# A change to a kernel

A Trainium2 kernel in raw Bass. Each change is traced through the code before it is run; then its result is given, and at the end why.

## The inputs

From the reference program:

~~~python
D_MODEL = 1024
BATCH = 1
SEQ = 512
DEPTH = 2
HEAD_DIM = 64
N_HEADS_SB = 4
N_HEADS_FOX = 4
DIL_PATTERNS = ((128, 1), (512, 4), (2048, 16))
N_HEADS_PER_DIL = 4
N_HEADS_DIL = N_HEADS_PER_DIL * len(DIL_PATTERNS)
N_HEADS_MEM = 4
N_MEM = 256
N_BRANCH = 4
Q_BLOCK = 128
ROPE_THETA = 10000.0
EPS = 1e-6
NEG_BIG = -1e4
W_SB = N_HEADS_SB * HEAD_DIM
W_FOX = N_HEADS_FOX * HEAD_DIM
W_DILQKV = N_HEADS_DIL * HEAD_DIM
W_DIL = N_HEADS_PER_DIL * HEAD_DIM
W_MEM = N_HEADS_MEM * HEAD_DIM
IN_SPLITS = (W_SB,) * 4 + (W_FOX,) * 4 + (N_HEADS_FOX,) + (W_DILQKV,) * 3 + (W_DIL, W_MEM, W_MEM, N_BRANCH * D_MODEL)
D_IN = 4 * W_SB + 4 * W_FOX + N_HEADS_FOX + 3 * W_DILQKV + W_DIL + 2 * W_MEM + N_BRANCH * D_MODEL
kernel_name = 'hybrid_sb_fox_dilated_mem_gated'
F32 = jnp.float32
_drawn_inputs = setup_inputs
def setup_inputs(seed: int = 0) -> dict:
    key = jax.random.key(seed)
    ks = jax.random.split(key, 13)
    def nrm(k, shape, fan_in):
        return jax.random.normal(k, shape, F32) * fan_in ** -0.5
    return {
        'x': jax.random.normal(ks[0], (BATCH, SEQ, D_MODEL), F32),
        'mem': jax.random.normal(ks[1], (BATCH, N_MEM, D_MODEL), F32),
        'ln_gain': 1.0 + 0.02 * jax.random.normal(ks[2], (DEPTH, D_MODEL), F32),
        'mem_ln_gain': 1.0 + 0.02 * jax.random.normal(ks[3], (DEPTH, D_MODEL), F32),
        'qk_gain': 1.0 + 0.02 * jax.random.normal(ks[4], (DEPTH, 6, HEAD_DIM), F32),
        'w_in': nrm(ks[5], (DEPTH, D_MODEL, D_IN), D_MODEL),
        'b_forget': jax.random.uniform(ks[6], (DEPTH, N_HEADS_FOX), F32, 2.0, 6.0),
        'w_mem_kv': nrm(ks[7], (DEPTH, D_MODEL, 2 * W_MEM), D_MODEL),
        'w_br_sb': nrm(ks[8], (DEPTH, W_SB, D_MODEL), W_SB),
        'w_br_fox': nrm(ks[9], (DEPTH, W_FOX, D_MODEL), W_FOX),
        'w_br_dil': nrm(ks[10], (DEPTH, W_DIL, D_MODEL), W_DIL),
        'w_br_mem': nrm(ks[11], (DEPTH, W_MEM, D_MODEL), W_MEM),
        'w_out': nrm(ks[12], (DEPTH, D_MODEL, D_MODEL), D_MODEL),
    }
def setup_inputs(seed=0):
    import zlib
    import numpy as np
    out = dict(_drawn_inputs(seed))
    spreads = {}
    factors = {'ln_gain': 5.208, 'mem_ln_gain': 8.0, 'qk_gain': 8.0}
    for name, (base, spread) in spreads.items():
        noise = np.random.default_rng([zlib.crc32(name.encode()), seed]).standard_normal(out[name].shape)
        drawn = base * np.exp(spread * noise) if base else spread * noise
        out[name] = __import__('jax').numpy.asarray(drawn.astype(out[name].dtype))
    for name, factor in factors.items():
        out[name] = (out[name] * factor).astype(out[name].dtype)
    return out
~~~

## The kernel

This version passes the check below. Parts that the changes do not touch are left out, as marked.

~~~python
from contextlib import ExitStack
import concourse.bass as bass
import numpy as np
from concourse import mybir
P = 128
D = 1024
S = 512
MEM = 256
DEPTH = 2
KT = D // P
HALF = KT // 2
TT = S // P
HD = 64
NH = 4
NG = 3
STRIDE = 4
ROPE_THETA = 10000.0
EPS = 1e-6
NEG = -1e30
EXP_CAP = 1e19
RAW_SLOTS = 4
SPLIT_SLOTS = 4
P_SLOTS = 3
ROOM = 5
F32 = mybir.dt.float32
F32R = mybir.dt.float32r
ALU = mybir.AluOpType
ACT = mybir.ActivationFunctionType
AX = mybir.AxisListType
DIL, SB, MM, FOX = "dil", "sb", "mem", "fox"
BRANCHES = (DIL, SB, MM, FOX)
W = NH * HD
COLS = {
# ... lines 34 to 39 left out
D_IN = GATE0 + 4 * D
GATE_ORDER = {SB: 0, FOX: 1, DIL: 2, MM: 3}
GAIN = {(FOX, "q"): 0, (FOX, "k"): 1, (DIL, "q"): 2, (DIL, "k"): 3, (MM, "q"): 4, (MM, "k"): 5}
N_ATT = {DIL: (4, 4), MM: (2, 2), FOX: (3, 4)}
class Tile:
    def __init__(self, kind, branch, idx):
        self.kind, self.branch, self.idx = kind, branch, idx
        self.items = []
        self.n = 0
        self.width = MEM if kind in ("mk", "mv") else S
    @property
    def normed(self):
        return self.kind == "mk" or (self.kind in "qk" and self.branch != SB)
    @property
    def rope(self):
        return self.kind in "qk" and self.branch == DIL
    @property
    def raw(self):
        return self.kind not in ("g", "y", "o")
def plan_layer():
    steps, tiles, stream = [], [], []
    def add(kind, *args):
        steps.append((kind, *args))
    def source(t):
        if t.kind in ("mk", "mv"):
            return [("kv", h, (t.idx + 2 * (t.kind == "mv")) * P) for h in range(2)]
        if t.kind == "g":
            return [("in", h, GATE0 + GATE_ORDER[t.branch] * D + t.idx * P) for h in range(2)]
        if t.kind == "y":
            return [(t.branch, 0, t.idx * P)]
        if t.kind == "o":
            return [("out", h, t.idx * P) for h in range(2)]
        return [("in", h, COLS[t.branch][t.kind] + t.idx * P) for h in range(2)]
    def source_tiles(item):
        return 2 if stream[item][0] in BRANCHES else HALF
    def new(kind, branch=None, idx=0):
        t = Tile(kind, branch, idx)
        t.n = len(tiles)
        for s in source(t):
            t.items.append(len(stream))
            stream.append(s)
        tiles.append(t)
        return t
    def scores(b):
        if b == SB:
            order = [(p, j, e) for p in range(2) for j in reversed(range(TT)) for e in range(2)]
            for s in range(len(order) + 4):
                for kind, lag in (("sb_z", 0), ("sb_sum", 3), ("sb_pv", 4), ("sb_plus", 1), ("sb_soft", 0)):
                    if 0 <= s - lag < len(order):
                        yield (kind, *order[s - lag])
                if s >= 4 and order[s - 4][1:] == (0, 1):
                    yield ("pair", b, order[s - 4][0])
            return
        rows, cols = N_ATT[b]
        for h in range(NH):
            for c in range(rows):
                yield ("row", b, h, c)
        yield from [("room",)] * ROOM
        yield ("max", b)
        yield from [("room",)] * ROOM
        order = [(h, c) for h in range(NH) for c in range(cols)]
        later = []
        for s in range(len(order) + 2):
            if s < len(order):
                yield ("col", b, *order[s])
            if later:
                yield later.pop(0)
            if s >= 2:
                yield ("pv", b, *order[s - 2])
                h, c = order[s - 2]
                if c == cols - 1:
                    yield ("fin", b, h)
                    later += [("inv", b, h), ("fin2", b, h)]
                    if h % 2:
                        later.append(("pair", b, h // 2))
        yield from later
    last = [None, None]
    def dense(group, others=()):
        others = list(others)
        places = sum(source_tiles(n) for t in group for n in t.items)
        done = given = 0
        for t in group:
            for h, item in enumerate(t.items):
                add("split", item + SPLIT_SLOTS - 1)
                for i in range(source_tiles(item)):
                    add("mm", t, h, i)
                    done += 1
                    while given * places < len(others) * done:
                        steps.append(others[given])
                        given += 1
                if h == 0 and last[0]:
                    add("post2", last[0])
                    if last[1] and last[1].rope:
                        add("post4", last[1])
                if h == len(t.items) - 1:
                    add("post1", t)
                    if last[0]:
                        add("post3", last[0])
                    last[:] = t, last[0]
    def pair_of(kind, b):
        return [new(kind, b, i) for i in range(2)]
    for kt in range(KT):
        add("h", kt)
        if kt % 2 and kt // 2 < SPLIT_SLOTS - 1:
            add("split", kt // 2)
    add("h_end")
    dense([new("q", DIL, 0)])
    dense([new("q", DIL, i) for i in range(1, 6)], [("mem_square",), ("mem_scale",)] + [("mem_t", c) for c in range(4)])
    dense([new("k", DIL, i) for i in range(6)] + [new("v", DIL, i) for i in range(6)] + pair_of("z", DIL))
    dense(pair_of("mk", MM) + pair_of("mv", MM))
    dense(pair_of("z", SB) + pair_of("q", SB) + pair_of("k", SB) + pair_of("v", SB)
          + pair_of("z", MM) + [new("f", FOX)] + pair_of("q", MM) + pair_of("k", FOX), [*scores(DIL), *scores(SB)] + [("room",)] * 6)
    dense(pair_of("q", FOX) + pair_of("v", FOX) + pair_of("z", FOX) + [new("g", DIL, dt) for dt in range(KT)],
          [*scores(MM), *scores(FOX)])
    for dt in range(KT):
        dense([new("g", SB, dt)] + ([new("y", FOX, dt - 1)] if dt else []))
        dense([new("g", MM, dt), new("y", DIL, dt), new("y", SB, dt)])
        dense([new("g", FOX, dt), new("y", MM, dt)])
    dense([new("y", FOX, KT - 1)])
    dense([new("o", None, dt) for dt in range(KT)])
    add("x_sum")
    add("post2", last[0])
    add("post3", last[0])
    steps = [s for s in steps if s[0] != "split" or s[1] < len(stream)]
    return steps, tiles, stream
class Signal:
    def __init__(self, sem, keys):
        self.sem = sem
        self.n = {k: i + 1 for i, k in enumerate(keys)}
        assert len(self.n) == len(keys)
    def of(self, key):
        return self.sem, self.n[key]
class Ring:
    def __init__(self, n, users):
        self.n, self.users = n, users
        self.at = {u[0]: i for i, u in enumerate(users)}
    def slot(self, user):
        return self.at[user] % self.n
    def before(self, user):
        i = self.at[user] - self.n
        return self.users[i][1].of(self.users[i][2]) if i >= 0 else None
# ... lines 181 to 197 left out
    rope = np.stack([np.concatenate([cos, cos] * 2), np.concatenate([-sin, sin] * 2)], 1)
    return dict(square=square, pick=pick, rope=rope.astype(np.float32))
IDENT, HEADSUM, ONES, LATER, EARLIER, M_CAUSAL, M_STRICT, M_BAND, M_COMB = range(9)
def build(nc, x_in, mem_in_dram, ln_gain, mem_ln_gain, qk_gain, w_in, b_forget, w_mem_kv, w_br, w_out,
          c_square, c_pick, c_rope, out):
    steps, tiles, stream = plan_layer()
    n_items = len(stream)
    of_kind = lambda kind: [s[1:] for s in steps if s[0] == kind]
    x_dram = nc.dram_tensor("x_scratch", (P, KT * S), F32, kind="Internal").ap()
    ctx = ExitStack()
    with ctx:
        def sb(name, shape, dt=F32):
            return ctx.enter_context(nc.sbuf_tensor(name, shape, dt))
        def bank(name):
            return ctx.enter_context(nc.psum_tensor(name, [P, 512], F32))
        def sem(name):
            return ctx.enter_context(nc.semaphore(name))
        h_hi = sb("h_hi", [P, KT, S], F32R)
        h_lo = sb("h_lo", [P, KT, S], F32R)
        w_raw = sb("w_raw", [P, RAW_SLOTS, HALF * P])
        w_hi = sb("w_hi", [P, SPLIT_SLOTS, HALF * P], F32R)
        w_lo = sb("w_lo", [P, SPLIT_SLOTS, HALF * P], F32R)
# ... lines 220 to 235 left out
        rope = sb("rope", [P, 2, S])
# ... lines 237 to 283 left out
        T = bank("turn")
        R = [bank("score0"), bank("score1")]
        O, A0, A1 = bank("out0"), bank("acc0"), bank("acc1")
        const_in = sem("const_in")
        setup = sem("setup")
        setup_pool = sem("setup_pool")
        x_tok_in = [sem(f"x_tok_in{i}") for i in range(TT)]
        ident_in = sem("ident_in")
        ones_in = sem("ones_in")
        first_squares = sem("first_squares")
        first_square_used = sem("first_square_used")
        first_rstd = sem("first_rstd")
        x_turned = sem("x_turned")
        x_placed = sem("x_placed")
        out_turned = sem("out_turned")
# ... lines 299 to 301 left out
        layer_sems = []
        def lsem(name):
            layer_sems.append(sem(name))
            return layer_sems[-1]
        def signal(name, keys):
            return Signal(lsem(name), list(keys))
        def posts(i, test):
            return [s[1].n for s in steps if s[0] == f"post{i}" and test(s[1])]
        def last_y(t):
            return (t.kind, t.branch, t.idx) == ("y", FOX, KT - 1)
        def plain(t):
            return t.branch == SB and t.kind in ("q", "k")
# ... lines 314 to 320 left out
        ln_placed = lsem("ln_placed")
        params_in = lsem("params_in")
        mem_in = lsem("mem_in")
        x_saved = lsem("x_saved")
        x_back = lsem("x_back")
        w_in_sem = [lsem(f"w_in{i}") for i in range(RAW_SLOTS)]
        w_hi_ready = signal("w_hi_ready", range(n_items))
        w_lo_ready = signal("w_lo_ready", range(n_items))
        w_used = signal("w_used", range(n_items))
        gains_ready = signal("gains_ready", [0])
        h_full = signal("h_full", range(KT))
        h_hi_ready = signal("h_hi_ready", range(KT))
        h_lo_ready = [signal("h_lo_even", range(0, KT, 2)), signal("h_lo_odd", range(1, KT, 2))]
        mem_squared = signal("mem_squared", [0, 1])
# ... lines 335 to 406 left out
        def bank_taken(t):
            if t.raw:
                return squared if t.normed else raw_ready, t.n
            return {"g": (sig_exp, t.n), "y": (y_gated, t.n), "o": (x_new, t.idx)}[t.kind]
        def raw_through(t):
            if t.kind == "z":
                return z_ready, t.n
            if t.kind == "f":
                return f_sum, "softplus"
            if t.n in v_turned.n:
                return v_turned, t.n
            return (normed_ready, t.n) if t.normed else (qk_lo_ready, t.n)
# ... lines 419 to 482 left out
        def wait(eng, what):
            if what:
                eng.wait_ge(*what)
        def end_layer(eng, l):
            eng.drain().then_inc(layer_done, 1)
            eng.wait_ge(layer_go, l + 1)
        def rows_of(h):
            return slice(h % 2 * HD, h % 2 * HD + HD)
        def den_rows(h):
            return rows_of(h + 1)
        def flat(ap):
            return ap.rearrange("p a s -> p (a s)")
        def item_width(n):
            return (2 if stream[n][0] in BRANCHES else HALF) * P
        def token_stage(i):
            return (flat(raw[:, :, :]), flat(sig[:, :, :]), mem_tok[:, 0, :], mem_tok[:, 1, :])[i]
        def x_square_place(kt):
            return sig[:, kt % 2, :] if kt else turned[:, :]
        def out_bank(i, a):
            return (R[a], (O, A0)[a])[i % 2]
        def sb_width(j):
            return S - j * P
        def sig_place(t):
            return sig_dil[:, t.idx, :] if (t.kind, t.branch) == ("g", DIL) else sig[:, sig_ring.slot(t.n), :]
        def qk_place(t):
            if t.kind == "mk":
                return mk_hi[:, t.idx, :], mk_lo[:, t.idx, :]
            hi, lo = (q_of if t.kind == "q" else k_of)[t.branch]
            i = t.idx + (k_first[t.branch] if t.kind == "k" else 0)
            return hi[:, i, :], lo[:, i, :]
        @block.sync
        def _(sp):
            for i in range(TT):
                sp.dma_start(token_stage(i), x_in[i * P:(i + 1) * P, :]).then_inc(x_tok_in[i], 16)
                if i == 0:
                    sp.dma_start(first_ident, c_square[:, IDENT, :]).then_inc(ident_in, 16)
                    sp.dma_start(ones[:, :], c_square[:, ONES, :]).then_inc(ones_in, 16)
            for i in range(DEPTH):
                sp.dma_start(ln_all[:, i * KT:(i + 1) * KT], ln_gain[i, :, :]).then_inc(const_in, 16)
            sp.dma_start(headsum[:, :], c_square[:, HEADSUM, :]).then_inc(const_in, 16)
            sp.dma_start(rope[:, :, :], c_rope).then_inc(const_in, 16)
            stage = flat(probs[:, :, :])
            sp.dma_start(stage[:, P:7 * P].rearrange("p (a b) -> p a b", b=P), c_square[:, LATER:, :])\
                .then_inc(const_in, 16)
            sp.dma_start(stage[0:NH, 7 * P:11 * P].rearrange("p (a b) -> p a b", b=P), c_pick).then_inc(const_in, 16)
            sp.wait_ge(x_placed, 2 * TT)
            with sp.Fori(0, DEPTH) as l:
                def small_loads():
                    for a in range(2):
                        sp.dma_start(qk_g[a * HD:(a + 1) * HD, :], qk_gain[l, :, :]).then_inc(params_in, 16)
                    sp.dma_start(mem_g, mem_ln_gain[l, :, :]).then_inc(params_in, 16)
                    sp.dma_start(bias_f, b_forget[l, :, :]).then_inc(params_in, 16)
                    for i in range(2):
                        sp.dma_start(mem_tok[:, i, :], mem_in_dram[i * P:(i + 1) * P, :]).then_inc(mem_in, 16)
                saves = {RAW_SLOTS + 2 * kt: kt for kt in range(KT)}
                backs = {tiles[tile_at["y", DIL, kt]].items[-1] + 6: kt for kt in range(KT)}
                for n, (name, half, col) in enumerate(stream):
                    if n >= RAW_SLOTS:
                        sp.wait_ge(*w_lo_ready.of(n - RAW_SLOTS))
                    if name in BRANCHES:
                        src = w_br[name][l, :, :, col:col + P]
                        dst = w_raw[:, n % RAW_SLOTS, 0:2 * P].rearrange("p (k c) -> p k c", k=2)
                    else:
                        full = {"in": w_in, "kv": w_mem_kv, "out": w_out}[name]
                        src = full[l, :, half * HALF:(half + 1) * HALF, col:col + P]
                        dst = w_raw[:, n % RAW_SLOTS, :].rearrange("p (k c) -> p k c", k=HALF)
                    sp.dma_start(dst, src).then_inc(w_in_sem[n % RAW_SLOTS], 16)
                    if n == RAW_SLOTS - 1:
                        small_loads()
                    if n in saves:
                        kt = saves[n]
                        sp.dma_start(x_dram[:, kt * S:(kt + 1) * S], xT[:, kt, :]).then_inc(x_saved, 16)
                    if n in backs:
                        kt = backs[n]
                        if kt == 0:
                            sp.wait_ge(x_saved, 16 * KT)
                        sp.wait_ge(*y_gated.of(tile_at["y", DIL, kt]))
                        sp.dma_start(xT[:, kt, :], x_dram[:, kt * S:(kt + 1) * S]).then_inc(x_back, 16)
                sp.wait_ge(layer_done, 4)
                sp.sem_clear(range(layer_sems[0].num, layer_sems[-1].num + 1))
                sp.sem_inc(layer_go, 1)
            for i in range(TT):
                for copied in out_copied:
                    sp.wait_ge(copied, i + 1)
                sp.dma_start(out[i * P:(i + 1) * P, :], token_stage(i)).then_inc(out_stored, 16)
            sp.wait_ge(out_stored, 16 * TT)
        @block.tensor
        def _(pe):
            def mm(o, lhsT, rhs, start=False, stop=False):
                return nc.tensor.matmul(o, lhsT, rhs, start=start, stop=stop, skip_group_check=True)
            def three(o, wh, wl, xh, xl, start, stop):
                mm(o, wh, xh, start=start)
                mm(o, wh, xl)
                return mm(o, wl, xh, stop=stop)
            def first_sums(i):
                for a in range(2):
                    n = 2 * i + a
                    pe.wait_ge(first_squares, n + 1)
                    for k in range(4):
                        last = mm(T[:, i * P:(i + 1) * P], ones[:, :],
                                  first_square_place[n % 5][:, k * P:(k + 1) * P], start=n == 0 and k == 0,
                                  stop=n == 2 * TT - 1 and k == 3)
                    last.then_inc(first_square_used, 1)
# ... lines 586 to 597 left out
                if i:
                    first_sums(i - 1)
            first_sums(TT - 1)
            pe.wait_ge(x_placed, 2 * TT)
            pe.wait_ge(const_in, 16 * (4 + DEPTH))
            pe.wait_ge(setup, 4)
            pe.wait_ge(setup_pool, 2)
            with pe.Fori(0, DEPTH) as l:
                seen = {}
                def once(what):
                    sem_, n = what
                    if seen.get(sem_.num, 0) < n:
                        seen[sem_.num] = n
                        pe.wait_ge(sem_, n)
                def operand(t, kt):
                    if t.kind in ("mk", "mv"):
                        once(mem_lo_ready.of(kt // 2))
                        c = slice(kt % HALF * MEM, (kt % HALF + 1) * MEM)
                        return mem_hi[kt // HALF][:, c], mem_lo[kt // HALF][:, c]
                    if t.kind == "y":
                        once(og_lo_ready.of((t.branch, kt)))
                        return og[t.branch][0][kt], og[t.branch][1][kt]
                    if t.kind == "o":
                        once(last_m.of("lo") if kt == KT - 1 else m_lo_ready.of(kt))
                        return m_hi[kt], m_lo[kt]
                    once(h_lo_ready[kt % 2].of(kt))
                    return h_hi[:, kt, :], h_lo[:, kt, :]
                def times(ap, n):
                    return ap[:, None, :].to_broadcast((P, n, P))
                def qk_there(kind, branch, idx):
                    once(qk_lo_ready.of(tile_at[kind, branch, idx]))
                for s in steps:
                    kind = s[0]
                    if kind == "x_sum":
# ... lines 632 to 634 left out
                        pe.wait_ge(*x_squares.of(KT - 1))
                        mm(T[:, :], ones[:, :], x_square_place(KT - 1), stop=True).then_inc(x_total.sem, 1)
                    elif kind == "mem_t":
                        c = s[1]
# ... lines 639 to 645 left out
                    elif kind == "mm":
                        t, half, i = s[1:]
                        n = t.items[half]
                        o = dense_bank[dense_ring.slot(t.n)][:, 0:t.width]
                        parts = item_width(n) // P
                        if half == 0 and i == 0:
                            wait(pe, dense_ring.before(t.n))
                        if i == 0:
                            pe.wait_ge(*w_lo_ready.of(n))
                        xh, xl = operand(t, half * HALF + i)
                        wh = w_hi[:, n % SPLIT_SLOTS, i * P:(i + 1) * P]
                        wl = w_lo[:, n % SPLIT_SLOTS, i * P:(i + 1) * P]
                        last = three(o, wh, wl, xh, xl, half == 0 and i == 0, half == len(t.items) - 1 and i == parts - 1)
                        if i == parts - 1:
                            last.then_inc(w_used.sem, 1)
                    elif kind == "post2" and s[1].normed:
                        t = s[1]
# ... lines 663 to 683 left out
                    elif kind == "row":
# ... lines 685 to 687 left out
                        bank_ = R[score_ring.slot(s)]
                        def mask(at, which, stop=True):
                            return mm(bank_[:, at:at + P], rc(which), rc(IDENT), stop=stop)
                        if b == FOX:
# ... lines 692 to 748 left out
                        def products(at, width, tile, keys, queries):
                            key_tile = tile + k_first[b]
                            three(bank_[:, at:at + width], kh[rows, key_tile, keys], kl[rows, key_tile, keys],
                                  qh[rows, tile, queries], ql[rows, tile, queries], at == 0, False)
                        def less_maximum(at, width, row, stop=False):
                            return mm(bank_[:, at:at + width], pick[:, h, :], row, stop=stop)
                        def masked(at, blocks):
                            n = int(np.prod(blocks.shape[1:])) // P
                            o = bank_[:, at:at + n * P]
                            if len(blocks.shape) == 3:
                                o = o.rearrange("p (a c) -> p a c", c=P)
                            return mm(o, rc(IDENT), blocks, stop=True)
# ... lines 761 to 794 left out
                        def values(v, i, tile):
                            once(v_ready.of(tile))
                            return (v[:, i, pair, 0:2, :] if h % 2 == 0 else v[:, i, pair, 1:3, :])\
                                .rearrange("p s c -> p (s c)")
# ... lines 799 to 815 left out
                    elif kind == "sb_z":
# ... lines 817 to 823 left out
                        three(bank_[:, 0:sb_width(j)], sk_hi[rows, p, keys], sk_lo[rows, p, keys], sq_hi[rows, p, queries],
                              sq_lo[rows, p, queries], True, False)
                        mm(bank_[:, 0:P], rc(IDENT), rc(M_STRICT), stop=True).then_inc(z_done.sem, 1)
                    elif kind == "sb_sum":
                        p, j, e = key = s[1:]
# ... lines 829 to 833 left out
                        mm(a, rc(LATER), keep_hi[:, n, 0:sb_width(j)], start=j == TT - 1)
                        mm(a, rc(LATER), keep_lo[:, n, 0:sb_width(j)], stop=j == 0).then_inc(sum_done.sem, 1)
                    elif kind == "sb_pv":
                        p, j, e = key = s[1:]
# ... lines 838 to 854 left out
                    for k in range(4):
                        last = nc.tensor.transpose(out_bank(i, a)[:, k * P:(k + 1) * P], xT[:, 4 * a + k, i * P:(i + 1) * P],
                                                   ident)
                    last.then_inc(out_turned, 1)
        @block.scalar
        def _(act):
            act.preload_act_table_set("natural_log_exp_and_others")
            act.wait_ge(setup, 2)
            for n in range(2 * TT):
                act.wait_ge(x_placed, n + 1)
                if n >= 5:
                    act.wait_ge(first_square_used, n - 4)
                i, a = n // 2, n % 2
                act.activation(first_square_place[n % 5].rearrange("p (k c) -> p k c", k=4),
                               xT[:, 4 * a:4 * a + 4, i * P:(i + 1) * P], ACT.Square).then_inc(first_squares, 1)
            act.wait_ge(first_square_used, 2 * TT)
            act.activation(inv_den[:, :], T[:, :], ACT.Ln, scale=1.0 / D, bias=eps).then_inc(first_rstd, 1)
            act.wait_ge(first_rstd, 1)
            act.activation(inv_den[:, :], inv_den[:, :], ACT.Exp, scale=-0.5).then_inc(first_rstd, 1)
            with act.Fori(0, DEPTH) as l:
                def log_exp(t):
                    act.wait_ge(*sig_capped.of(t.n))
                    act.activation(sig_place(t), sig_place(t), ACT.Ln).then_inc(sig_ln.sem, 1)
                    act.wait_ge(*sig_ln.of(t.n))
                    act.activation(sig_place(t), sig_place(t), ACT.Exp, scale=-1.0).then_inc(sig_ready.sem, 1)
                for s in steps:
                    kind = s[0]
                    if kind == "split":
                        n = s[1]
                        act.wait_ge(w_in_sem[n % RAW_SLOTS], 16 * (n // RAW_SLOTS + 1))
                        if n >= SPLIT_SLOTS:
                            act.wait_ge(*w_used.of(n - SPLIT_SLOTS))
                        c = slice(0, item_width(n))
                        act.activation(w_hi[:, n % SPLIT_SLOTS, c], w_raw[:, n % RAW_SLOTS, c], ACT.Copy)\
                            .then_inc(w_hi_ready.sem, 1)
                    elif kind == "post1" and s[1].kind == "o":
                        kt = s[1].idx
                        act.wait_ge(*x_new.of(kt))
                        if kt >= 3:
                            act.wait_ge(*x_summed.of(kt - 2))
                        act.activation(x_square_place(kt), xT[:, kt, :], ACT.Square).then_inc(x_squares.sem, 1)
                    elif kind == "mem_square":
                        act.wait_ge(mem_in, 32)
                        for i in range(2):
                            if i:
                                act.wait_ge(*mem_squared.of(0))
                            act.activation(flat(sig[:, :, :]), mem_tok[:, i, :], ACT.Square,
                                           accum_out=mem_ms[:, i:i + 1]).then_inc(mem_squared.sem, 1)
# ... lines 903 to 918 left out
                    elif kind == "mem_t":
                        c = s[1]
                        act.wait_ge(*mem_full.of(c))
                        act.activation(mem_hi[c // 2][:, c % 2 * S:(c % 2 + 1) * S], probs[:, mem_ring.slot(c), :],
                                       ACT.Copy).then_inc(mem_hi_ready.sem, 1)
                    elif kind == "post1" and s[1].kind in ("z", "g"):
                        t = s[1]
# ... lines 926 to 1070 left out
            def add_squares(squares, summed, kt):
                dve.wait_ge(squares, kt + 1)
                if kt >= 2:
                    dve.wait_ge(summed, kt - 1)
                dve.tensor_tensor(turned[:, :], turned[:, :], x_square_place(kt), ALU.add).then_inc(summed, 1)
# ... lines 1076 to 1083 left out
                def h_low(kt):
                    dve.wait_ge(*h_hi_ready.of(kt))
                    dve.tensor_tensor(h_lo[:, kt, :], h_stage[kt], f(h_hi[:, kt, :]), ALU.subtract)\
                        .then_inc(h_lo_ready[0].sem, 1)
                def cap(t):
                    dve.wait_ge(*sig_exp.of(t.n))
                    dve.tensor_scalar(sig_place(t), sig_place(t), EXP_CAP, 1.0, ALU.min, ALU.add)\
                        .then_inc(sig_capped.sem, 1)
# ... lines 1092 to 1227 left out
                        def negated(out_, in_):
                            return dve.tensor_reduce(out=out_, in_=in_, axis=AX.X, op=ALU.max, negate=True)
# ... lines 1230 to 1320 left out
                dve.wait_ge(out_turned, 2 * i + 1)
                dve.tensor_copy(token_stage(i)[:, 0:S], out_bank(i, 0)[:, :]).then_inc(out_copied[0], 1)
        @block.gpsimd
        def _(pool):
            pool.memset(vt[:, :, :, 1, :], 1.0).then_inc(setup_pool, 1)
            pool.memset(vm[:, :, :, 1, :], 1.0).then_inc(setup_pool, 1)
            pool.wait_ge(x_placed, 2 * TT)
            with pool.Fori(0, DEPTH) as l:
                for s in steps:
                    kind = s[0]
                    if kind == "split":
                        n = s[1]
                        pool.wait_ge(*w_hi_ready.of(n))
                        if n >= SPLIT_SLOTS:
                            pool.wait_ge(*w_used.of(n - SPLIT_SLOTS))
                        c = slice(0, item_width(n))
                        pool.tensor_tensor(w_lo[:, n % SPLIT_SLOTS, c], w_raw[:, n % RAW_SLOTS, c],
                                           f(w_hi[:, n % SPLIT_SLOTS, c]), ALU.subtract).then_inc(w_lo_ready.sem, 1)
                    elif kind == "h" and s[1] % 2:
                        kt = s[1]
                        pool.wait_ge(*h_hi_ready.of(kt))
                        pool.tensor_tensor(h_lo[:, kt, :], h_stage[kt], f(h_hi[:, kt, :]), ALU.subtract)\
                            .then_inc(h_lo_ready[1].sem, 1)
                    elif kind == "mem_t":
                        c = s[1]
                        part = slice(c % 2 * S, (c % 2 + 1) * S)
                        pool.wait_ge(*mem_hi_ready.of(c))
                        pool.tensor_tensor(mem_lo[c // 2][:, part], probs[:, mem_ring.slot(c), :],
                                           f(mem_hi[c // 2][:, part]), ALU.subtract).then_inc(mem_lo_ready.sem, 1)
                    elif kind == "post1" and (s[1].kind, s[1].branch, s[1].idx) == ("v", DIL, 0):
                        pool.wait_ge(x_saved, 16 * KT)
                        pool.memset(v_dil[:, :].rearrange("p (a s c) -> p a s c", s=3, c=HD)[:, :, 1, :], 1.0)\
                            .then_inc(ones_set.sem, 1)
                    elif kind == "post3" and s[1].kind == "z":
                        t = s[1]
                        pool.wait_ge(*mem_turned.of(3))
                        b = BRANCHES.index(t.branch)
                        if b >= 2:
                            pool.wait_ge(*pair_gated.of((BRANCHES[b - 2], t.idx)))
                        pool.wait_ge(*sig_ready.of(t.n))
                        pool.tensor_tensor(silu_z[:, b % 2, t.idx, :], raw[:, raw_ring.slot(t.n), :], sig_place(t), ALU.mult)\
                            .then_inc(z_ready.sem, 1)
                    elif kind == "post3" and s[1].n in cos_done.n and s[1].normed:
                        t = s[1]
                        pool.wait_ge(*halves_turned.of(t.n))
                        pool.tensor_tensor(normed[:, :], normed[:, :], rope[:, 0, :], ALU.mult).then_inc(cos_done.sem, 1)
                    elif kind == "post1" and s[1].kind == "y" and s[1].branch != DIL and not last_y(s[1]):
                        t = s[1]
                        pool.wait_ge(*y_gated.of(t.n))
                        first = t.branch == BRANCHES[1]
                        if not first:
                            pool.wait_ge(y_added.sem, y_added.n[t.n] - 1)
                        a = acc[t.idx % 2][:, :]
                        pool.tensor_tensor(a, a, gated[gated_ring.slot(t.n)], ALU.add).then_inc(y_added.sem, 1)
                    elif kind == "post3" and s[1].kind == "y" and s[1].branch == FOX and not last_y(s[1]):
                        t = s[1]
                        pool.wait_ge(*m_hi_ready.of(t.idx))
                        pool.tensor_tensor(m_lo[t.idx], acc[t.idx % 2][:, :], f(m_hi[t.idx]), ALU.subtract)\
                            .then_inc(m_lo_ready.sem, 1)
# ... lines 1380 to 1392 left out
def kernel(x, mem, ln_gain, mem_ln_gain, qk_gain, w_in, b_forget, w_mem_kv,
# ... lines 1394 to 1396 left out
    def features_down(g):
        return np.asarray(g).reshape(DEPTH, KT, P).transpose(0, 2, 1)
# ... lines 1399 to 1410 left out
    ap = {k[3:]: nc.dram_tensor(k, v.shape, mybir.dt.from_np(v.dtype), kind="ExternalInput").ap()
          for k, v in arrays.items()}
    result = nc.dram_tensor("result", (S, D), F32, kind="ExternalOutput").ap()
    def rows_split(w):
        return w.rearrange("l (k p) c -> l p k c", p=P)
# ... lines 1416 to 1423 left out
~~~

## The check

Each version is built for the chip and then run in the instruction-level simulator with its race detector on. The run must end, and the outputs must be finite and agree with the reference within bounds. A version can fail by a data race, a semaphore race, a deadlock, NaN or inf, wrong values, a read of memory that it has not written, or a refusal by the build. The simulator fills memory that was never written with NaN and refuses most reads of bytes that still belong to an earlier tile.

## Change 1, to the kernel above

~~~diff
--- before.py
+++ after.py
@@ -20,6 +20,7 @@
 EXP_CAP = 1e19
 RAW_SLOTS = 4
 SPLIT_SLOTS = 4
+EARLY = SPLIT_SLOTS - 1
 P_SLOTS = 3
 ROOM = 5
 F32 = mybir.dt.float32
@@ -113,39 +114,56 @@
                     if h % 2:
                         later.append(("pair", b, h // 2))
         yield from later
-    last = [None, None]
-    def dense(group, others=()):
+    waiting = {2: [], 3: [], 4: []}
+    def dense(group, others=(), lag=1, abreast=False):
         others = list(others)
         places = sum(source_tiles(n) for t in group for n in t.items)
         done = given = 0
-        for t in group:
-            for h, item in enumerate(t.items):
+        if abreast:
+            pairs = [(a, h) for h in range(2) for a in group]
+            for n, (a, h) in enumerate(pairs):
+                item = group[0].items[0] + n
+                stream[item] = source(a)[h]
+                a.items[h] = item
+            order = [(a, h, i) for h in range(2) for i in range(HALF) for a in group]
+        else:
+            order = [(t, h, i) for t in group for h, item in enumerate(t.items) for i in range(source_tiles(item))]
+        for t, h, i in order:
+            item = t.items[h]
+            if i == 0:
                 add("split", item + SPLIT_SLOTS - 1)
-                for i in range(source_tiles(item)):
-                    add("mm", t, h, i)
-                    done += 1
-                    while given * places < len(others) * done:
-                        steps.append(others[given])
-                        given += 1
-                if h == 0 and last[0]:
-                    add("post2", last[0])
-                    if last[1] and last[1].rope:
-                        add("post4", last[1])
-                if h == len(t.items) - 1:
-                    add("post1", t)
-                    if last[0]:
-                        add("post3", last[0])
-                    last[:] = t, last[0]
+            add("mm", t, h, i)
+            done += 1
+            while given * places < len(others) * done:
+                steps.append(others[given])
+                given += 1
+            if i < source_tiles(item) - 1:
+                continue
+            if h == 0:
+                rope = waiting[4]
+                waiting[4] = []
+                while len(waiting[2]) >= lag and not (waiting[3] and waiting[3][-1].rope and waiting[2][0].rope):
+                    waiting[3].append(waiting[2].pop(0))
+                    add("post2", waiting[3][-1])
+                for r in rope:
+                    add("post4", r)
+            if h == len(t.items) - 1:
+                add("post1", t)
+                for r in waiting[3]:
+                    add("post3", r)
+                waiting[4] += [r for r in waiting[3] if r.rope]
+                waiting[3] = []
+                waiting[2].append(t)
     def pair_of(kind, b):
         return [new(kind, b, i) for i in range(2)]
     for kt in range(KT):
         add("h", kt)
-        if kt % 2 and kt // 2 < SPLIT_SLOTS - 1:
-            add("split", kt // 2)
     add("h_end")
-    dense([new("q", DIL, 0)])
-    dense([new("q", DIL, i) for i in range(1, 6)], [("mem_square",), ("mem_scale",)] + [("mem_t", c) for c in range(4)])
-    dense([new("k", DIL, i) for i in range(6)] + [new("v", DIL, i) for i in range(6)] + pair_of("z", DIL))
+    dense([new("q", DIL, i) for i in range(2)], lag=2, abreast=True)
+    dense([new("q", DIL, i) for i in range(2, 6)], [("mem_square",), ("mem_scale",)] + [("mem_t", c) for c in range(4)],
+          lag=2)
+    dense([new("k", DIL, i) for i in range(6)], lag=2)
+    dense([new("v", DIL, i) for i in range(6)] + pair_of("z", DIL))
     dense(pair_of("mk", MM) + pair_of("mv", MM))
     dense(pair_of("z", SB) + pair_of("q", SB) + pair_of("k", SB) + pair_of("v", SB)
           + pair_of("z", MM) + [new("f", FOX)] + pair_of("q", MM) + pair_of("k", FOX), [*scores(DIL), *scores(SB)] + [("room",)] * 6)
@@ -157,9 +175,10 @@
         dense([new("g", FOX, dt), new("y", MM, dt)])
     dense([new("y", FOX, KT - 1)])
     dense([new("o", None, dt) for dt in range(KT)])
+    for j in range(EARLY):
+        add("early", j)
     add("x_sum")
-    add("post2", last[0])
-    add("post3", last[0])
+    assert all(t.kind == "o" for t in waiting[2])
     steps = [s for s in steps if s[0] != "split" or s[1] < len(stream)]
     return steps, tiles, stream
 class Signal:
@@ -289,6 +308,9 @@
         setup_pool = sem("setup_pool")
         x_tok_in = [sem(f"x_tok_in{i}") for i in range(TT)]
         ident_in = sem("ident_in")
+        first_w_in = sem("first_w_in")
+        first_hi = sem("first_hi")
+        first_lo = sem("first_lo")
         ones_in = sem("ones_in")
         first_squares = sem("first_squares")
         first_square_used = sem("first_square_used")
@@ -324,8 +346,11 @@
         x_saved = lsem("x_saved")
         x_back = lsem("x_back")
         w_in_sem = [lsem(f"w_in{i}") for i in range(RAW_SLOTS)]
-        w_hi_ready = signal("w_hi_ready", range(n_items))
-        w_lo_ready = signal("w_lo_ready", range(n_items))
+        w_next_in = lsem("w_next_in")
+        w_hi_ready = signal("w_hi_ready", range(EARLY, n_items))
+        w_lo_ready = signal("w_lo_ready", range(EARLY, n_items))
+        early_hi = signal("early_hi", range(EARLY))
+        early_lo = signal("early_lo", range(EARLY))
         w_used = signal("w_used", range(n_items))
         gains_ready = signal("gains_ready", [0])
         h_full = signal("h_full", range(KT))
@@ -512,6 +537,16 @@
             return hi[:, i, :], lo[:, i, :]
         @block.sync
         def _(sp):
+            def load_item(n, layer, loaded):
+                name, half, col = stream[n]
+                if name in BRANCHES:
+                    src = w_br[name][layer, :, :, col:col + P]
+                    dst = w_raw[:, n % RAW_SLOTS, 0:2 * P].rearrange("p (k c) -> p k c", k=2)
+                else:
+                    full = {"in": w_in, "kv": w_mem_kv, "out": w_out}[name]
+                    src = full[layer, :, half * HALF:(half + 1) * HALF, col:col + P]
+                    dst = w_raw[:, n % RAW_SLOTS, :].rearrange("p (k c) -> p k c", k=HALF)
+                sp.dma_start(dst, src).then_inc(loaded, 16)
             for i in range(TT):
                 sp.dma_start(token_stage(i), x_in[i * P:(i + 1) * P, :]).then_inc(x_tok_in[i], 16)
                 if i == 0:
@@ -525,7 +560,10 @@
             sp.dma_start(stage[:, P:7 * P].rearrange("p (a b) -> p a b", b=P), c_square[:, LATER:, :])\
                 .then_inc(const_in, 16)
             sp.dma_start(stage[0:NH, 7 * P:11 * P].rearrange("p (a b) -> p a b", b=P), c_pick).then_inc(const_in, 16)
+            for n in range(RAW_SLOTS):
+                load_item(n, 0, first_w_in)
             sp.wait_ge(x_placed, 2 * TT)
+            sp.wait_ge(first_lo, EARLY)
             with sp.Fori(0, DEPTH) as l:
                 def small_loads():
                     for a in range(2):
@@ -534,20 +572,13 @@
                     sp.dma_start(bias_f, b_forget[l, :, :]).then_inc(params_in, 16)
                     for i in range(2):
                         sp.dma_start(mem_tok[:, i, :], mem_in_dram[i * P:(i + 1) * P, :]).then_inc(mem_in, 16)
-                saves = {RAW_SLOTS + 2 * kt: kt for kt in range(KT)}
+                saves = {RAW_SLOTS + 2 + 2 * kt: kt for kt in range(KT)}
                 backs = {tiles[tile_at["y", DIL, kt]].items[-1] + 6: kt for kt in range(KT)}
-                for n, (name, half, col) in enumerate(stream):
-                    if n >= RAW_SLOTS:
+                for n in range(RAW_SLOTS, n_items):
+                    if n - RAW_SLOTS >= EARLY:
                         sp.wait_ge(*w_lo_ready.of(n - RAW_SLOTS))
-                    if name in BRANCHES:
-                        src = w_br[name][l, :, :, col:col + P]
-                        dst = w_raw[:, n % RAW_SLOTS, 0:2 * P].rearrange("p (k c) -> p k c", k=2)
-                    else:
-                        full = {"in": w_in, "kv": w_mem_kv, "out": w_out}[name]
-                        src = full[l, :, half * HALF:(half + 1) * HALF, col:col + P]
-                        dst = w_raw[:, n % RAW_SLOTS, :].rearrange("p (k c) -> p k c", k=HALF)
-                    sp.dma_start(dst, src).then_inc(w_in_sem[n % RAW_SLOTS], 16)
-                    if n == RAW_SLOTS - 1:
+                    load_item(n, l, w_in_sem[n % RAW_SLOTS])
+                    if n == RAW_SLOTS:
                         small_loads()
                     if n in saves:
                         kt = saves[n]
@@ -558,6 +589,10 @@
                             sp.wait_ge(x_saved, 16 * KT)
                         sp.wait_ge(*y_gated.of(tile_at["y", DIL, kt]))
                         sp.dma_start(xT[:, kt, :], x_dram[:, kt * S:(kt + 1) * S]).then_inc(x_back, 16)
+                sp.wait_ge(*w_lo_ready.of(n_items - 1))
+                for n in range(RAW_SLOTS):
+                    load_item(n, (l + 1) % DEPTH, w_next_in)
+                sp.wait_ge(w_next_in, 16 * RAW_SLOTS)
                 sp.wait_ge(layer_done, 4)
                 sp.sem_clear(range(layer_sems[0].num, layer_sems[-1].num + 1))
                 sp.sem_inc(layer_go, 1)
@@ -601,6 +636,7 @@
             pe.wait_ge(x_placed, 2 * TT)
             pe.wait_ge(const_in, 16 * (4 + DEPTH))
             pe.wait_ge(setup, 4)
+            pe.wait_ge(first_lo, EARLY)
             pe.wait_ge(setup_pool, 2)
             with pe.Fori(0, DEPTH) as l:
                 seen = {}
@@ -650,7 +686,7 @@
                         parts = item_width(n) // P
                         if half == 0 and i == 0:
                             wait(pe, dense_ring.before(t.n))
-                        if i == 0:
+                        if i == 0 and n >= EARLY:
                             pe.wait_ge(*w_lo_ready.of(n))
                         xh, xl = operand(t, half * HALF + i)
                         wh = w_hi[:, n % SPLIT_SLOTS, i * P:(i + 1) * P]
@@ -858,6 +894,8 @@
                     last.then_inc(out_turned, 1)
         @block.scalar
         def _(act):
+            def split_high(j):
+                return act.activation(w_hi[:, j, :], w_raw[:, j, :], ACT.Copy)
             act.preload_act_table_set("natural_log_exp_and_others")
             act.wait_ge(setup, 2)
             for n in range(2 * TT):
@@ -867,6 +905,9 @@
                 i, a = n // 2, n % 2
                 act.activation(first_square_place[n % 5].rearrange("p (k c) -> p k c", k=4),
                                xT[:, 4 * a:4 * a + 4, i * P:(i + 1) * P], ACT.Square).then_inc(first_squares, 1)
+            act.wait_ge(first_w_in, 16 * RAW_SLOTS)
+            for j in range(EARLY):
+                split_high(j).then_inc(first_hi, 1)
             act.wait_ge(first_square_used, 2 * TT)
             act.activation(inv_den[:, :], T[:, :], ACT.Ln, scale=1.0 / D, bias=eps).then_inc(first_rstd, 1)
             act.wait_ge(first_rstd, 1)
@@ -881,7 +922,8 @@
                     kind = s[0]
                     if kind == "split":
                         n = s[1]
-                        act.wait_ge(w_in_sem[n % RAW_SLOTS], 16 * (n // RAW_SLOTS + 1))
+                        if n >= RAW_SLOTS:
+                            act.wait_ge(w_in_sem[n % RAW_SLOTS], 16 * (n // RAW_SLOTS))
                         if n >= SPLIT_SLOTS:
                             act.wait_ge(*w_used.of(n - SPLIT_SLOTS))
                         c = slice(0, item_width(n))
@@ -893,6 +935,11 @@
                         if kt >= 3:
                             act.wait_ge(*x_summed.of(kt - 2))
                         act.activation(x_square_place(kt), xT[:, kt, :], ACT.Square).then_inc(x_squares.sem, 1)
+                    elif kind == "early":
+                        j = s[1]
+                        act.wait_ge(w_next_in, 16 * RAW_SLOTS)
+                        act.wait_ge(*w_used.of(n_items - 1))
+                        split_high(j).then_inc(early_hi.sem, 1)
                     elif kind == "mem_square":
                         act.wait_ge(mem_in, 32)
                         for i in range(2):
@@ -1324,6 +1371,11 @@
         def _(pool):
             pool.memset(vt[:, :, :, 1, :], 1.0).then_inc(setup_pool, 1)
             pool.memset(vm[:, :, :, 1, :], 1.0).then_inc(setup_pool, 1)
+            def split_low(j):
+                return pool.tensor_tensor(w_lo[:, j, :], w_raw[:, j, :], f(w_hi[:, j, :]), ALU.subtract)
+            for j in range(EARLY):
+                pool.wait_ge(first_hi, j + 1)
+                split_low(j).then_inc(first_lo, 1)
             pool.wait_ge(x_placed, 2 * TT)
             with pool.Fori(0, DEPTH) as l:
                 for s in steps:
@@ -1336,6 +1388,9 @@
                         c = slice(0, item_width(n))
                         pool.tensor_tensor(w_lo[:, n % SPLIT_SLOTS, c], w_raw[:, n % RAW_SLOTS, c],
                                            f(w_hi[:, n % SPLIT_SLOTS, c]), ALU.subtract).then_inc(w_lo_ready.sem, 1)
+                    elif kind == "early":
+                        pool.wait_ge(*early_hi.of(s[1]))
+                        split_low(s[1]).then_inc(early_lo.sem, 1)
                     elif kind == "h" and s[1] % 2:
                         kt = s[1]
                         pool.wait_ge(*h_hi_ready.of(kt))
~~~

### Trace

1. Hunks in order.
 - `EARLY = 3`.
 - `plan_layer`: `waiting` queues replace `last`. `dense` gains `lag` and `abreast`, the splits inside the "h" steps go, and `early` steps are added before `x_sum`. The final `post2`/`post3` go.
 - New semaphores: `first_w_in`, `first_hi`, `first_lo`, and per layer `w_next_in`, `early_hi`, `early_lo`. `w_hi_ready` and `w_lo_ready` are keyed from 3.
 - SP: `load_item`, four loads before the loop, loop loads from n = 4, and next-layer loads at the end. `saves` shifts by 2.
 - PE: a `first_lo` wait, and no `w_lo_ready` wait for n < 3.
 - ACT: `split_high` before the loop and in `early`; the `w_in` threshold changes.
 - Pool: `split_low` in the same places.

2. Abreast items. Tiles a and b are created with items [0,1] and [2,3]. `pairs` is (a,0),(b,0),(a,1),(b,1), so `stream[0..3]` become a half 0, b half 0, a half 1, b half 1, with a.items = [0,2] and b.items = [1,3]. Every `source` here is an "in" item of full width. The last matmuls finish in the order 0, 1, 2, 3, so `w_used` still counts in key order.

3. Does the interleaving mix accumulations? `start` is true at half 0, i 0 of each tile, and the banks come from `dense_ring.slot(t.n)`. With at least two dense banks (the list is left out) a and b sit in separate banks. The Trainium skill's PSUM page confines a `first_mm` clear to the output's own bank, so neither start clears the other's sum.

4. Splits. Every item adds split item+3 at i = 0, giving 3, 4, 5, 6 and on to n_items-1, the rest filtered. `w_lo_ready.of(3)` is 1, and split 3 is the first increment. Split 4 waits for `w_used.of(0)`; PE reaches the end of item 0 without a further split from ACT, because items 0 to 2 were prepared. Split 6 waits for item 2, whose interleaved partner item 3 needs only split 3. No cycle here.

5. Raw loads. Items 4, 5, 6 are loaded without a `w_lo_ready` wait. In layer 0 `sp.wait_ge(first_lo, EARLY)` shows slots 0 to 2 read by Pool, and Pool followed `first_hi`. Slot 3 is reloaded at n = 7 after `w_lo_ready.of(3)`. The ACT threshold for n = 4 is 16*(4//4) = 16, the first loop load of slot 0; for n = 8 it is 32. Correct.

6. Do four DMAs on one semaphore create an ambiguous wait? `first_w_in` is waited for at 64 only, the total, and `w_next_in` likewise. The DMA page's warning concerns lower counts; none is used. Item 3 has no own wait in the split, but ACT has passed 64 in program order (layer 0) or in `early` (layer 1).

7. End of a layer. SP waits for `w_lo_ready.of(n_items - 1)`, the complete count, so all ACT and Pool reads of `w_raw` are over. ACT then waits for `w_next_in` 64 and `w_used.of(n_items - 1)` before writing `w_hi[0..2]`. Pool follows `early_hi`, which carries PE's and the DMA's order. The last PE work needs no early result, so nothing waits in a circle.

8. Nobody waits on `early_lo`. Is its increment ordered with the clear? Pool's `end_layer` does `eng.drain().then_inc(layer_done, 1)`, and SP waits for 4 before `sem_clear`. The PSUM page calls an increment on a drain a valid barrier. The same chain through `layer_go` orders PE's unwaited reads of `w_lo[0..2]` in the next layer. The three `first_*` semaphores are not layer semaphores and are not cleared.

9. `(l + 1) % DEPTH` selects 1, then 0. In the last layer it reloads layer 0 weights that nobody reads; the address stays in bounds. The printed lines do not show whether remainder on the loop register is accepted; nothing printed refuses it.

10. Early writes before the loop. Could `first_square_place` or `first_ident` alias the weight buffers? In the passing code SP loads `w_raw` after `x_placed` only, not after `first_square_used`, so `w_raw` cannot hold squares without a race. `w_hi` and `w_lo` are now written before `first_square_used` reaches 8, and the list of places is left out. The constant stage leaves columns 0 to P of `probs` free, which suits `first_ident`, but its definition is also unseen.

11. Post order with lag 2. a and b get post1. q2 half 0 gives post2 a; q2 half 1 gives post1 q2, then post3 a. q3 half 0 gives post2 b, post4 a; q3 half 1 gives post1 q3, post3 b. At the change to lag 1: v0 half 0 gives post2 k4 and the rope guard stops k5; v1 half 0 gives post2 k5, post2 v0, post4 k4. At most one rope tile is between post2 and post3, as before.

12. Is `raw` large enough? `token_stage(0)` is `flat(raw[:, :, :])` and takes 1024 columns, so `raw` has two slots. q2 reuses a's slot in post1 and must wait for `normed_ready` of a, per `raw_through`. If `normed_ready` is given in post2, or the raw copy runs on another engine than the norm, this proceeds. If one engine does the copy in post1 and the norm in post3, it blocks for ever. Those lines are left out; this is the riskiest spot.

13. Saves. kt = 7 now follows item 20, which needs split 16, emitted at item 13. The Pool wait for `x_saved` at post1 of v0 (items 24, 25) comes later, so no cycle. `small_loads` after item 4 still follows `x_placed`.

14. Removed tail posts. With lag 1 only the last "o" tile remains in `waiting[2]`. The printed post2 on PE requires `normed` and the printed post3 on Pool excludes "o"; PE's `x_sum` takes the last square from `x_squares`. The remaining handlers are partly unseen.

15. Weighing. No printed line gives a certain fault. The riskiest new accesses are the early `w_hi`/`w_lo` writes, closed across layers by `w_used.of(n_items - 1)` and the drained `layer_done`. A deadlock on the two raw slots is the main remaining possibility, resting on unseen lines. The forecast is a pass, with moderate confidence.

Verdict before the run: it passes the check (chance of passing: 64 in 100).

### Result

The version passed the check.

## Why change 1 passed

A near version failed with a data race:

~~~text
RaceCondition: Single-core race (core 0)
WRITE(w_raw) without proper synchronization with prior op READ(w_raw) which is Activation instruction #9, but this WRITE is only synchronized with Activation instructions through #4. The current op is SDMA packets on HWDGE queue of SP (qSPDynamicHW) engines 0,1,2,3,4,5,6,7,8,9,10,11,12,13,14,15 (#16 on engine 0).
Prior Instruction I-5044 : ACT Activation wait:S[first_w_in]>=64 out=[dt.float32r@w_hi_set:[[2048, 128], [1, 512]]] in=[dt.float32@w_raw_set:[[2048, 128], [1, 512]], 0, 1, 0] func=ActivationFunctionType.Copy  update:S[first_hi]++1
[cut]
~~~

From that version to this one:

~~~diff
--- before.py
+++ after.py
@@ -564,4 +564,5 @@
                 load_item(n, 0, first_w_in)
             sp.wait_ge(x_placed, 2 * TT)
+            sp.wait_ge(first_lo, EARLY)
             with sp.Fori(0, DEPTH) as l:
                 def small_loads():
~~~

The weakest place is the refill of the raw weight slots at the head of the loop. Before the change, SP waited for `w_lo_ready.of(n - RAW_SLOTS)` for every n of 4 or more, which showed that Pool, and ACT before it, had finished with the slot. Now items 0 to 2 have no key in that signal, and `if n - RAW_SLOTS >= EARLY` skips the wait for items 4, 5 and 6, which overwrite slots 0, 1 and 2.

In layer 0 those slots are read by `split_high` and `split_low` before the loop. `sp.wait_ge(first_lo, EARLY)` closes both: Pool raises `first_lo` after each subtraction, and each subtraction waited for `first_hi` from ACT. In layer 1 the drains counted by `layer_done` order the early reads before the refill.

The near version lacks only that line. Its message names a `w_raw` write on SP's DMA queue against the ACT read that waits for `first_w_in` and raises `first_hi`: `split_high`. The write is likely item 4 into slot 0; the message names no item. The remaining `x_placed` wait says nothing about that read.

The rule is from the Trainium skill: engines run in parallel and only semaphores order them. A run on a chip: not run.

The trace in hindsight. Step 5 decided it: it names items 4, 5 and 6 as unguarded by `w_lo_ready` and gives `sp.wait_ge(first_lo, EARLY)` with the `first_hi` chain as what closes layer 0. Step 8 supplies the drain that covers layer 1.

One remark in step 9 is false: the `early` steps run in the last layer too, so `split_high` and `split_low` do read the reloaded layer 0 weights there; what nobody uses is the result of those splits. The verdict does not rest on it.

Step 15 put the `w_hi`/`w_lo` writes first in risk, while the near run shows the raw refill to be the place that breaks. Steps 3, 9, 10, 12 and 14 leaned partly on left-out lines. The pass settles, for the build and simulator, that `(l + 1) % DEPTH` is accepted, that the early splits raise no race with the square places, and that lag 2 does not deadlock on the two raw slots.

To carry over. When preloading takes the first items out of a per-item ready signal, list each buffer refill that waited on those keys and find the wait that now orders it after every reader, in the first loop trip and in later ones.
